# A change to a kernel

A Trainium2 kernel in Tile. Each change is traced through the code before it is run; then its result is given, and at the end why.

## The inputs

From the reference program:

~~~python
D_MODEL = 1024
BATCH = 1
SEQ = 512
DEPTH = 2
DEC_BATCH = 8
DEC_SEQ = 4
PAST_LEN = 512
PAGE_SIZE = 128
N_A_LAYERS = DEPTH // 2
N_B_LAYERS = DEPTH - N_A_LAYERS
HEAD_DIM = 64
RWKV_HEADS = D_MODEL // HEAD_DIM
DECAY_LORA = 64
AAA_LORA = 64
MV_LORA = 32
GN_EPS = 64e-5
RMS_EPS = 1e-6
ATT_HEADS = D_MODEL // HEAD_DIM
ATT_WIDTH = ATT_HEADS * HEAD_DIM
WINDOWS = (128, 512, 2048)
DILATIONS = (1, 4, 16)
N_GROUPS = len(WINDOWS)
ATT_SCALE = HEAD_DIM ** -0.5
ROPE_THETA = 10000.0
NEG_INF = -1e30
kernel_name = 'yoco_rwkv7_dilated_swa_step'
~~~

The reference program's inputs, by name, type and shape:

~~~text
x_prompt: float32 [1, 512, 1024]
x_sample: float32 [8, 4, 1024]
state_wkv: float32 [1, 8, 16, 64, 64]
state_shift: float32 [1, 8, 1024]
cache_kv_g0: float32 [8, 128, 2, 16, 64]
cache_kv_g1: float32 [8, 512, 2, 16, 64]
cache_kv_g2: float32 [8, 512, 2, 16, 64]
a_ln: float32 [1, 1024]
a_mu: float32 [1, 6, 1024]
a_w_in: float32 [1, 4, 1024, 1024]
a_w0: float32 [1, 1024]
a_w_lora_a: float32 [1, 1024, 64]
a_w_lora_b: float32 [1, 64, 1024]
a_a0: float32 [1, 1024]
a_a_lora_a: float32 [1, 1024, 64]
a_a_lora_b: float32 [1, 64, 1024]
a_v0: float32 [0, 1024]
a_v_lora_a: float32 [0, 1024, 32]
a_v_lora_b: float32 [0, 32, 1024]
a_k_k: float32 [1, 1024]
a_k_a: float32 [1, 1024]
a_r_k: float32 [1, 16, 64]
a_gn_w: float32 [1, 1024]
a_gn_b: float32 [1, 1024]
a_w_out: float32 [1, 1024, 1024]
kv_ln: float32 [1024]
w_kv: float32 [1024, 6144]
b_ln: float32 [1, 1024]
b_w_in: float32 [1, 1024, 4096]
b_w_out: float32 [1, 1024, 1024]
final_ln: float32 [1024]
~~~

## The kernel

This version passes the check below. Parts that the changes do not touch are left out, as marked.

~~~python
import numpy as np
import concourse.bass as bass
import concourse.tile as tile
from concourse import mybir
from contextlib import ExitStack
F32 = mybir.dt.float32
F32R = mybir.dt.float32r
AF = mybir.ActivationFunctionType
ALU = mybir.AluOpType
AX = mybir.AxisListType
PSUM = bass.MemoryType.PSUM
DRAM = bass.MemoryType.DRAM
P = 128
D = 1024
KT = 8
NP_ = 512
NS = 32
NT = NP_ + NS
HALF = ((0, 256), (256, 288))
H = 16
L = 64
NH = 9
NV = 3
NZ = 2
NM = 2
NB = 10
NX = 8
NRH = 5
NPT = 2
NPTB = 2
ENG = dict(ue="ss", xk="gvgvgggv", xr="vvvvvgvv", xv="ggvgggvv", xz="gggvgvvg", kp="v", al="v", rh="v", bk="g",
           w="ss", mv="vv", uv="gg", bt="s", kt="v", pr="s", ak="s", yc="s", ye="v", bo="gg", w1="ssss", tt="s")
NPU = 2
NPD = 2
BOTH = (0, 4, 5, 6, 7, 8, 11, 12, 16, 19, 21, 22, 23, 25, 26)
NQ = 4
NPC = 2
PLANB = """K00 Q01 K02 V01 Q00 s00 Q02 k00 K01 s01 x00 V00 K10 Q10 s10 K11 K12 Q11 Q12 s11 x10 V02 t00 t01 t02
# ... lines 39 to 46 left out
NBH = 8
NQK = 12
NVK = 6
NCV = 3
NDB = 2
NSB = 2
NPB = 1
NMB = 2
ENGB = dict(pt="vs", vtok="s", nat="s")
NCH = 8
NR = 2
PLAN = """H0 K0 K1 H1 H2 H3 H4 H5 K2 H6 H7 K3 K4 K5 K6 K7 X3 r0 r7 N a0 r1 a1 b0 e0 b1 e1 T0
X2 r2 r3 a3 r4 a2 r6 r5 X0 v1 v3 v0 b3 e3 M0 P0 F0 F1 F2 v2 C0 C1 b2 o1 F3 C2 C3 M1
P1 F4 F5 C4 e2 F6 C5 v4 F7 o0 C6 a5 T1 b5 o2 e5 a4 v5 M3 P3 F12 F13 C12 C7 b4 e4 T2 M2
P2 a6 b6 e6 F14 F15 o5 C13 C14 v6 a7 C15 F8 F9 F10 o4 C8 C9 F11 C10 b7 e7 M5 v7 P5 M4 P4 F16
# ... lines 62 to 65 left out
GN_EPS = 64e-5
RMS_EPS = 1e-6
DEC = 0.6065306597126334
NEG = -1e30
(P_ALN, P_MU, P_W0, P_A0, P_KK, P_KA, P_RK, P_GW, P_GB, P_KVLN, P_BLN, P_FLN) = (
    0, 1, 7, 8, 9, 10, 11, 12, 13, 14, 15, 16)
NPRM = 17
MU_R, MU_K, MU_V, MU_Z, MU_W, MU_A = 1, 2, 3, 4, 5, 6
class Kern:
    def __init__(self, tc, I, O, dbg=None, stop=None):
        self.tc, self.nc, self.I, self.O = tc, tc.nc, I, O
        self.dbg_fn = dbg
        self.stop = stop
    def dbg(self, name, ap):
        if self.dbg_fn is not None:
            self.dbg_fn(self.nc, name, ap)
    def bpair(self, name):
        t = self.bp.tile([P, 2 * NT], F32R, name=name, tag="B")
        return t[:, 0:NT], t[:, NT:2 * NT]
    def H_(self, name, dt=F32, wide=False):
        t = self.hp.tile([P, 560], dt, name=name, tag="H")
        return t if wide else t[:, 0:NT]
    def eng(self, op, i=0):
        e = ENG[op] if op in ENG else ENGB[op]
        e = e[i % len(e)]
        return {"v": self.nc.vector, "g": self.nc.gpsimd, "s": self.nc.scalar}[e]
    def mv_(self, op, out, in_, i=0):
        e = self.eng(op, i)
        (e.copy if e is self.nc.scalar else e.tensor_copy)(out, in_)
    def common(self, ctx):
        tc, nc = self.tc, self.nc
        self.cp = ctx.enter_context(tc.tile_pool(name="const", bufs=1))
        self.ident = self.cp.tile([P, P], F32, name="ident")
        nc.sync.dma_start(out=self.ident, in_=self.I["cst"][:, 0:P])
        self.prm = self.cp.tile([P, NPRM, KT], F32, name="prm")
        nc.scalar.dma_start(out=self.prm, in_=self.I["prm"])
        self.ones = self.cp.tile([P, P], F32, name="ones")
        nc.vector.memset(self.ones, 1.0)
        self.epsr = self.cp.tile([P, 3], F32, name="epsr")
# ... lines 105 to 108 left out
        self.hid = self.cp.tile([P, NT], F32, name="hid")
        self.dp = ctx.enter_context(tc.tile_pool(name="dscr", bufs=1, space=DRAM))
        self.wst = ctx.enter_context(tc.tile_pool(name="wst", bufs=2))
        self.bp = ctx.enter_context(tc.tile_pool(name="ba", bufs=NB))
        self.whl = ctx.enter_context(tc.tile_pool(name="whl", bufs=2))
    def load_w(self, src, gain=None):
        nc = self.nc
        st = self.wst.tile([P, KT, P], F32, name="wst", tag="wst")
        nc.sync.dma_start(out=st, in_=src)
        hi = self.whl.tile([P, KT, P], F32R, name="whi", tag="whi")
        lo = self.whl.tile([P, KT, P], F32R, name="wlo", tag="wlo")
# ... lines 120 to 129 left out
    def dense(self, w, xs, evac, both=False):
        nc = self.nc
        hi, lo = w
        def mm(ps, hf, kt):
            c0, n = HALF[hf]
            xh, xl = xs[kt]
            for i, (a, x) in enumerate(((hi, xh), (hi, xl), (lo, xh))):
                nc.tensor.matmul(ps[:, :n], lhsT=a[:, kt, :], rhs=x[:, c0:c0 + n], start=(kt == 0 and i == 0),
                                 stop=(kt == KT - 1 and i == 2))
        for hfs in (((0, 1),) if both else ((0,), (1,))):
            ps = {hf: self.pd.tile([P, 512], F32, name="dps", tag="d") for hf in hfs}
# ... lines 141 to 146 left out
    def split(self, src, name, eng=None):
        nc = self.nc
        hi, lo = self.xpair(name)
        nc.scalar.copy(hi, src)
        (eng or nc.vector).tensor_tensor(lo, src, hi.bitcast(F32), op=ALU.subtract)
        return hi, lo
    def sq_add(self, tot, x, kt, tmp, halves=False):
        for c0, n in HALF if halves else ((0, NT),):
            c = slice(c0, c0 + n)
            if kt == 0:
                self.nc.scalar.activation(tot[:, c], x[:, c], AF.Square)
            else:
                self.nc.scalar.activation(tmp[:, c], x[:, c], AF.Square)
                self.nc.vector.tensor_tensor(tot[:, c], tot[:, c], tmp[:, c], op=ALU.add)
    def rms(self, sq, psum, sp):
        nc = self.nc
        ps = psum("rsum")
        r = sp.tile([P, 6], F32, name="rtok", tag="sst", bufs=4)
# ... lines 165 to 178 left out
    def layer_a(self):
        tc, nc, I, O, prm = self.tc, self.nc, self.I, self.O, self.prm
        with ExitStack() as ctx:
            cp = ctx.enter_context(tc.tile_pool(name="ca", bufs=1))
            self.hp = ctx.enter_context(tc.tile_pool(name="ha", bufs=NH))
            rp = ctx.enter_context(tc.tile_pool(name="ra", bufs=NRH))
            bp = self.bp
            xp = ctx.enter_context(tc.tile_pool(name="xa", bufs=NX))
            mp = ctx.enter_context(tc.tile_pool(name="ma", bufs=NM))
            zp = ctx.enter_context(tc.tile_pool(name="za", bufs=NZ))
            np_ = ctx.enter_context(tc.tile_pool(name="na", bufs=8))
            vp = ctx.enter_context(tc.tile_pool(name="va", bufs=NV))
            sp = ctx.enter_context(tc.tile_pool(name="sa", bufs=2))
            tp = ctx.enter_context(tc.tile_pool(name="ta", bufs=1))
            self.pd = ctx.enter_context(tc.tile_pool(name="pd", bufs=NPD, space=PSUM))
            pt = ctx.enter_context(tc.tile_pool(name="pt", bufs=NPT, space=PSUM))
            pu = ctx.enter_context(tc.tile_pool(name="pu", bufs=NPU, space=PSUM))
            pc = ctx.enter_context(tc.tile_pool(name="pc", bufs=NPC, space=PSUM))
            H_ = self.H_
            sl, sv, su, sy = self.sl, self.sv, self.su, self.sy
            scr = {n: self.dp.tile([8, P, NT], F32, name="scr_" + n) for n in "krbcm"}
            rows = [self.dp.tile([4, NP_] if i else [16, NT], F32, name=f"rows{i}") for i in range(5)]
            at = [self.dp.tile([32, 64, 64], F32, name=f"at{g}") for g in range(4)]
            tt = [self.dp.tile([32, 64, 64], F32, name=f"tt{g}") for g in range(4)]
            sa = self.dp.tile([8, 8, 16, 64], F32, name="sas")
            def B_(name):
                return bp.tile([P, 2 * NT], F32, name=name, tag="B")
            def xpair(name):
                t = xp.tile([P, 2 * NT], F32R, name=name, tag="X")
                return t[:, 0:NT], t[:, NT:2 * NT]
            self.xpair = xpair
            def pv(i, kt):
                return prm[:, i, kt:kt + 1]
            def T8(n):
                return pt.tile([P, 512], F32, name=n, tag="t")
            G8 = T8
            def U8(n):
                return pu.tile([P, 512], F32, name=n, tag="u")
            def C8(n):
                return pc.tile([P, 512], F32, name=n, tag="c")
            def R_(name):
                return rp.tile([P, NT], F32, name=name, tag="R")
            def M_(name):
                return mp.tile([P, NT], F32, name=name, tag="M")
# ... lines 223 to 227 left out
            ss = cp.tile([P, KT, 8], F32, name="ss")
            nc.gpsimd.dma_start(out=ss, in_=I["ssT"])
            sel = cp.tile([P, 8, 16], F32, name="sel")
            nc.gpsimd.dma_start(out=sel, in_=I["cst"][:, 512:640])
            msk = cp.tile([P, 2, 64], F32, name="msk")
            nc.gpsimd.dma_start(out=msk, in_=I["cst"][:, 128:256])
            cblk = cp.tile([P, P], F32, name="cblk")
            nc.gpsimd.dma_start(out=cblk, in_=I["cst"][:, 256:384])
            bones = cp.tile([P, P], F32, name="bones")
            nc.gpsimd.dma_start(out=bones, in_=I["cst"][:, 384:512])
            hid = self.hid
            pr2 = cp.tile([P, 5, KT], F32, name="pr2")
# ... lines 240 to 243 left out
            omu = cp.tile([P, 6, KT], F32, name="omu")
            nc.vector.tensor_scalar(omu, prm[:, P_MU:P_MU + 6], -1.0, 1.0, op0=ALU.mult, op1=ALU.add)
            d0 = cp.tile([P, 520], F32, name="d0")
            nc.gpsimd.memset(d0, 1.0)
            nc.gpsimd.memset(d0.rearrange("p (a b) -> p a b", b=65)[:, :, 0:1], 0.0)
            plp = cp.tile([P, 8, 8], F32, name="plp")
            pls = cp.tile([P, 8, 40], F32, name="pls")
# ... lines 251 to 254 left out
            sh = cp.tile([P, KT, 9], F32, name="sh")
            xn = [None] * KT
            def norm(kt):
                t = xn[kt] = np_.tile([P, 560], F32, name="xn", tag="N")
                nc.gpsimd.memset(t[:, 0:1], 0.0)
                nc.gpsimd.tensor_copy(t[:, 513:521], ss[:, kt, :])
                for d, c, n, r in ((1, 0, NP_, bcs[0]), (521, NP_, NS, bcs[1])):
                    nc.vector.scalar_tensor_tensor(t[:, d:d + n], xt[kt][:, c:c + n], pv(P_ALN, kt), r,
                                                   op0=ALU.mult, op1=ALU.mult)
                nc.gpsimd.tensor_copy(sh[:, kt, 0:1], t[:, 512:513])
                nc.gpsimd.tensor_copy(sh[:, kt, 1:9], t[:, 545:553])
            def mix(s, kt, new=M_):
                m = new("mix")
                o = omu[:, s - P_MU, kt:kt + 1]
                nc.scalar.mul(m[:, 0:NP_], xn[kt][:, 1:513], o)
                nc.scalar.mul(m[:, NP_:NT], xn[kt][:, 521:553], o)
                nc.vector.scalar_tensor_tensor(m[:, 0:NP_], xn[kt][:, 0:NP_], pv(s, kt), m[:, 0:NP_],
                                               op0=ALU.mult, op1=ALU.add)
                nc.vector.scalar_tensor_tensor(m[:, NP_:NT], xn[kt][:, 513:545], pv(s, kt), m[:, NP_:NT],
                                               op0=ALU.mult, op1=ALU.add)
                return m
            def mixes(s):
                return [self.split(mix(s, kt), "x", self.eng("xr", kt)) for kt in range(KT)]
            W = I["wa"]
            def proj(u, xs, t):
                def evac(hf, c0, n, ps):
                    self.mv_("pr", t[:, c0:c0 + n], ps)
                self.dense(self.load_w(W[u]), xs, evac, both=u in BOTH)
                return t
            def inv_rows(d):
                n = d.shape[0] * d.shape[1] // P
                v = d.rearrange("r n -> (r n)").rearrange("(p m) -> p m", p=P)
                t = sp.tile([P, 68], F32, name="rinv", tag="rinv", bufs=1)[:, 0:n]
                nc.sync.dma_start(out=t, in_=v)
                nc.vector.reciprocal(t, t)
                nc.sync.dma_start(out=v, in_=t)
            def row_bc(j, p):
                r = rows[j]
                t = H_("rowb")[:, 0:r.shape[1]]
                for h in range(2):
                    i = 2 * p + h if j == 0 else 2 * (p % 2) + h
                    nc.sync.dma_start(out=t[64 * h:64 * h + 64], in_=r[i:i + 1, :].to_broadcast([64, r.shape[1]]))
                return t
# ... lines 298 to 304 left out
            def kproj(p):
                t = H_("kT")
                def evac(hf, c0, n, ps):
                    self.mv_("kt", t[:, c0:c0 + n], ps)
                    sq = sp.tile([P, 288], F32, name="sqk", tag="sqk")
                    nc.scalar.activation(sq[:, :n], ps, AF.Square, scale=pv(P_KK, p))
                    nc.tensor.matmul(ssp[hf][0:16, :n], lhsT=sel[:, p, :], rhs=sq[:, :n],
                                     start=(p == 0), stop=(p == 7))
# ... lines 313 to 333 left out
            def key_norms():
                rs = H_("rs")[0:16]
                for hf, (c0, n) in enumerate(HALF):
                    o = rs[:, c0:c0 + n]
                    nc.vector.tensor_scalar(o, ssp[hf][0:16, :n], 1e-24, None, op0=ALU.max)
                    nc.scalar.activation(o, o, AF.Sqrt)
                nc.sync.dma_start(out=rows[0], in_=rs)
                inv_rows(rows[0])
            AL, RH, BK, AK = ([None] * 8 for _ in range(4))
            PRE, POST = [None] * 8, [None] * 8
            def pre_a(p):
# ... lines 345 to 348 left out
                lb = sp.tile([P, P], F32, name="lb", tag="lb")
# ... lines 350 to 380 left out
            def pre_b(p):
# ... lines 382 to 386 left out
                self.eng("kp", p).tensor_tensor(kp, kp, kT[p], op=ALU.mult)
                nb = ta
                nc.vector.scalar_tensor_tensor(nb, ta, 1.0, kn, op0=ALU.add, op1=ALU.mult)
                sq = sp.tile([P, 4, NS], F32, name="sq", tag="sq")
# ... lines 391 to 396 left out
                def c64(t):
                    return t[:, 0:NP_].rearrange("p (a b) -> p a b", b=64)
# ... lines 399 to 401 left out
                self.eng("al", p).tensor_tensor(AL[p], AL[p], ppv[:, :, 0:64], op=ALU.mult)
                nc.vector.scalar_tensor_tensor(bk[:, :, 0:64], c64(nb), -0.5, ipv[:, :, 1:65], op0=ALU.mult, op1=ALU.mult)
                self.eng("bk", p).tensor_tensor(bk[:, :, 64:128], c64(kp), ipv[:, :, 1:65], op=ALU.mult)
                nc.vector.scalar_tensor_tensor(kp, rT[p], pv(P_RK, p), kp, op0=ALU.mult, op1=ALU.mult)
                self.eng("rh", p).tensor_tensor(RH[p], RH[p], ppv[:, :, 1:65], op=ALU.mult)
                gram(p)
                POST[p] = (kp, sq, st)
            def pre_e(p):
# ... lines 410 to 417 left out
                sqt = sp.tile([P, P], F32, name="sqt", tag="sqt", bufs=1)
                nc.scalar.copy(sqt, ps[:, 0:P])
                nc.sync.dma_start(out=sl.rearrange("q b h c -> (q b) (h c)")[:, p * P:(p + 1) * P], in_=sqt)
                mv = sp.tile([P, 8, 2, 8], F32, name="mv", tag="mv", bufs=1)
# ... lines 422 to 430 left out
                am = sp.tile([64, P], F32, name="am", tag="am")
# ... lines 432 to 435 left out
                amt = sp.tile([64, P], F32, name="amt", tag="am")
# ... lines 437 to 464 left out
            def tinv(g):
                a = tp.tile([P, 1024], F32, name="tA", tag="T", bufs=1)
                x = tp.tile([P, 512], F32, name="tX", tag="tX", bufs=1)
                av, x3 = a.rearrange("p (a b) -> p a b", b=32), x.rearrange("p (a b) -> p a b", b=16)
                lanes = [(q, b, slice(64 * q + 32 * b, 64 * q + 32 * b + 32), slice(32 * b, 32 * b + 32))
                         for q in range(2) for b in range(2)]
                for q, b, r, c in lanes:
# ... lines 472 to 475 left out
                tm = sp.tile([P, 144], F32, name="tT", tag="tT", bufs=1)
# ... lines 477 to 484 left out
                for q, b, r, c in lanes:
                    nc.sync.dma_start(out=tt[g][:, 32 * b + q:32 * b + 32:2, c], in_=xt[r])
            def tmerge(p):
                g = p // 2
                t = TT[p] = H_("TT")[:, 0:512].rearrange("p (c x) -> p c x", c=8)
                ab = sp.tile([P, 8, 32], F32, name="a21", tag="a21", bufs=1)
                for e in range(2):
                    l, q = slice(16 * (p % 2) + 8 * e, 16 * (p % 2) + 8 * e + 8), 64 * e
                    for b in (0, 32):
                        nc.sync.dma_start(out=t[q + b:q + b + 32, :, b:b + 32],
                                          in_=tt[g][l, b:b + 32, b:b + 32].rearrange("c s x -> s c x"))
                    nc.gpsimd.memset(t[q + 32:q + 64, :, 0:32], 0.0)
                    nc.sync.dma_start(out=ab[q + 32:q + 64], in_=at[g][l, 32:64, 0:32].rearrange("c s x -> s c x"))
                w1 = sp.tile([P, 2, 8, 32], F32, name="w1", tag="w1", bufs=1)
# ... lines 499 to 504 left out
                for c in range(8):
                    for e in range(2):
                        q = slice(64 * e, 64 * e + 32)
                        nc.tensor.matmul(pw[1][q, 32 * c:32 * c + 32], lhsT=t[q, c, 0:32],
                                         rhs=self.ident[q, q], start=True, stop=True)
                for i in range(2):
                    for e in range(2):
                        q = slice(64 * e, 64 * e + 32)
                        self.mv_("w1", w1[q, i], pw[i][q, 0:256].rearrange("p (c t) -> p c t", c=8), 2 * i + e)
                ps = U8("xps")
                for c in range(8):
                    for e in range(2):
                        q = slice(64 * e, 64 * e + 32)
                        nc.tensor.matmul(ps[q, 32 * c:32 * c + 32], lhsT=w1[q, 1, c, :], rhs=w1[q, 0, c, :],
                                         start=True, stop=True)
                for e in range(2):
                    q = slice(64 * e, 64 * e + 32)
                    self.mv_("tt", t[q, :, 32:64], ps[q, 0:256].rearrange("p (c t) -> p c t", c=8))
            TT, WW, Y = ([None] * 8 for _ in range(3))
            QQ, MV = {}, {}
            def prechain(p):
                ak, bk, rh, t = AK[p], BK[p], RH[p], TT[p]
                w = ak.rearrange("p c h x -> p (c h x)")
                WW[p] = w.rearrange("p (e c h x) -> p e c h x", e=2, c=4, h=2)
                ps = [U8("wwp") for _ in range(2)]
                for c in range(NCH):
                    e, c2 = c % 2, c // 2
                    q = slice(64 * e, 64 * e + 64)
                    for h in range(2):
                        o = 128 * c2 + 64 * h
                        for m in (0, 64):
                            nc.tensor.matmul(ps[e][m:m + 64, o:o + 64], lhsT=ak[q, c2, h, m:m + 64],
                                             rhs=t[q, 2 * c2 + h, :], start=True, stop=True)
                self.mv_("w", w[:, 0:512], ps[0])
                self.mv_("w", w[:, 512:1024], ps[1], 1)
                Y[p] = np_.tile([P, 560], F32, name="Y", tag="N")[:, 0:NT]
            RA, RB = slice(0, 64), slice(64, 128)
            def feed(p, i):
                bk, rh = BK[p], RH[p]
                pq = [U8("qvp"), U8("qbp")]
                for e in range(2):
                    c = 2 * i + e
                    for h in range(2):
                        r = slice(64 * h, 64 * h + 64)
                        for m in (0, 64):
                            nc.tensor.matmul(pq[h][m:m + 64, 64 * e:64 * e + 64], lhsT=bk[r, c, m:m + 64],
                                             rhs=rh[r, c, :], start=True, stop=True)
                for e in range(2):
                    t = 64 * (2 * i + e)
                    nc.tensor.transpose(pq[0][0:64, 256 + P * e:384 + P * e], vT[p][:, t:t + 64], self.ident)
                qq = QQ[p, i] = sp.tile([P, 2, 2, 64], F32, name="Q", tag="Q", bufs=NQ)
                for h in range(2):
                    nc.vector.tensor_tensor(qq[:, h], pq[h][:, 0:128].rearrange("p (e x) -> p e x", e=2),
                                            msk[:, None, 1, :].to_broadcast([P, 2, 64]), op=ALU.mult)
                mv = MV[p, i] = sp.tile([P, 2, 2, 64], F32, name="mv", tag="MV", bufs=NQ)
                v = pq[0][0:64, 256:512].rearrange("p (e h x) -> p e h x", e=2, h=2)
                self.mv_("mv", mv[RB, :, 0, :], v[:, :, 0, :])
                self.mv_("mv", mv[RA, :, 1, :], v[:, :, 1, :], 1)
                if i == 0:
                    nc.gpsimd.memset(mv[RA, 0, 0, :], 0.0)
                    nc.gpsimd.memset(mv[RB, 0, 1, :], 0.0)
                b2 = bk[:, 2 * i:2 * i + 2]
                nc.gpsimd.tensor_tensor(b2, b2, plp[:, p, 2 * i:2 * i + 2, None].to_broadcast([P, 2, P]), op=ALU.mult)
                for e in range(2):
                    nc.tensor.transpose(pq[1][:, 256 + P * e:384 + P * e], b2[:, e], self.ident)
                self.mv_("bt", b2.rearrange("p c x -> p (c x)"), pq[1][:, 256:512])
            def step(p, c2):
                uv = sp.tile([P, 2, 2, 64], F32, name="uv", tag="uv", bufs=2)
                mv, qq = MV[p, c2], QQ[p, c2]
                self.mv_("uv", uv[RB, :, 0, :], mv[RB, :, 0, :])
                self.mv_("uv", uv[RB, :, 1, :], mv[RA, :, 1, :], 1)
                ps = C8("cps")
                for e in range(2):
                    c, o = 2 * c2 + e, 128 * e
                    for h, r in ((0, RA), (1, RB)):
                        nc.tensor.matmul(ps[r, o:o + 64], lhsT=WW[p][:, e, c2, h, :], rhs=mv[:, e, h, :],
                                         start=(e == 0), stop=True, skip_group_check=True)
                    for h, r in ((0, RA), (1, RB)):
                        self.mv_("ue", uv[RA, e, h, :], ps[r, o:o + 64], h)
                    for h, r in ((0, RA), (1, RB)):
                        nc.tensor.matmul(ps[r, o + 64:o + 128], lhsT=BK[p][:, c, 64 * h:64 * h + 64],
                                         rhs=uv[:, e, h, :], start=False, stop=True,
                                         skip_group_check=True)
                    if c < 7:
                        nx = MV[p, c2 + e]
                        d = (nx[RA, 1 - e, 0, :], nx[RB, 1 - e, 1, :])
                    else:
                        fin = sp.tile([P, 64], F32, name="fin", tag="fin")
                        d = (fin[RA], fin[RB])
                    for h, r in ((0, RA), (1, RB)):
                        nc.vector.scalar_tensor_tensor(d[h], mv[r, e, h, :], plp[r, p, c:c + 1],
                                                       ps[r, o + 64:o + 128], op0=ALU.mult, op1=ALU.add)
                    y = 256 + 64 * e
                    for h, r in ((0, RA), (1, RB)):
                        nc.tensor.matmul(ps[r, y:y + 64], lhsT=mv[r, e, h, :], rhs=RH[p][r, c, :],
                                         start=False, stop=False, skip_group_check=True)
                    for h, r in ((0, RA), (1, RB)):
                        nc.tensor.matmul(ps[r, y:y + 64], lhsT=uv[:, e, h, :], rhs=qq[:, h, e, :],
                                         start=False, stop=True, skip_group_check=True)
                self.mv_("ye", Y[p][:, 128 * c2:128 * c2 + 128], ps[:, 256:384])
                if c2 == 3:
                    nc.sync.dma_start(out=O["wkvp"][p], in_=fin)
            def bonus(p):
                t = zp.tile([P, NT], F32, name="bsum", tag="Z")
                nc.sync.dma_start(out=t, in_=scr["b"][p])
                nc.gpsimd.tensor_copy(pls[:, p, 0:32], vT[p][:, NP_:NT])
                self.eng("bo").tensor_tensor(t, t, vT[p], op=ALU.mult)
                self.eng("bo", 1).tensor_scalar(t, t, pv(P_GB, p), None, op0=ALU.add)
                nc.gpsimd.dma_start(out=scr["c"][p], in_=t)
            def lane_values(p):
                ps = T8("vps")
                nc.tensor.transpose(ps[0:40, 0:P], pls[:, p, :], self.ident)
                svt = sp.tile([40, P], F32, name="svt", tag="svt", bufs=1)
                nc.scalar.copy(svt, ps[0:40, 0:P])
                nc.sync.dma_start(out=sv.rearrange("q h c -> q (h c)")[:, p * P:(p + 1) * P], in_=svt)
            def sample_lanes():
                q1, q2, lv = H_("q1"), H_("q2"), H_("lv")
                for j, t in enumerate((q1, q2)):
                    nc.sync.dma_start(out=t[:, 0:512].rearrange("p (q c) -> p q c", q=8),
                                      in_=sl.rearrange("q b h c -> (b h) q c")[:, 8 * j:8 * j + 8, :])
# ... lines 625 to 629 left out
                gs = sp.tile([P, 8, 8], F32, name="gs", bufs=1)
# ... lines 631 to 637 left out
                def lane(t, j):
                    return t[:, 64 * j:64 * j + 64]
                def acc(dst, a, sc):
                    nc.vector.scalar_tensor_tensor(dst, a, sc, dst, op0=ALU.mult, op1=ALU.add)
# ... lines 642 to 652 left out
            YS = cp.tile([P, 8, NS], F32, name="YS")
            ZS = cp.tile([P, 8, NS], F32, name="ZS")
            Z = [None] * 8
            normed = set()
            def gn_sample():
                for p in range(8):
                    y = sp.tile([32, P], F32, name="yt", tag="yt", bufs=1)
# ... lines 660 to 668 left out
                sq = sp.tile([P, 288], F32, name="sqs", tag="sqk")
# ... lines 670 to 697 left out
            def gn_apply(g):
                normed.add(g)
                for p in (2 * g, 2 * g + 1):
                    y = Y[p][:, 0:NP_]
                    bv = H_("bv")[:, 0:NP_]
                    nc.sync.dma_start(out=bv, in_=scr["c"][p][:, 0:NP_])
                    nrm = row_bc(1 + g, p)
                    nc.vector.tensor_tensor(y, y, nrm, op=ALU.mult)
                    nc.vector.scalar_tensor_tensor(y, y, pv(P_GW, p), bv, op0=ALU.mult, op1=ALU.add)
            def zproj(p):
                hold = p // 2 not in normed
                if hold:
                    Z[p] = zp.tile([P, NT], F32, name="zg", tag="Z")
                def evac(hf, c0, n, ps):
                    th = sp.tile([P, 288], F32, name="zth", tag="sqk")
                    t = Z[p][:, c0:c0 + n] if hold else th[:, :n]
                    nc.scalar.activation(th[:, :n], ps, AF.Tanh, scale=0.5)
                    nc.vector.scalar_tensor_tensor(t, th[:, :n], 1.0, ps, op0=ALU.add, op1=ALU.mult)
                    if hf:
                        nc.gpsimd.tensor_copy(ZS[:, p], t[:, 256:288])
                    if not hold:
                        y = Y[p][:, c0:c0 + 256]
                        nc.vector.scalar_tensor_tensor(y, y, 0.5, t[:, 0:256], op0=ALU.mult, op1=ALU.mult)
                self.dense(self.load_w(W[24 + p]), xz, evac, both=24 + p in BOTH)
            def gate(p):
                if Z[p] is not None:
                    y = Y[p][:, 0:NP_]
                    nc.vector.scalar_tensor_tensor(y, y, 0.5, Z[p][:, 0:NP_], op0=ALU.mult, op1=ALU.mult)
                nc.vector.scalar_tensor_tensor(Y[p][:, NP_:NT], YS[:, p], 0.5, ZS[:, p], op0=ALU.mult, op1=ALU.mult)
            def vproj(p):
                vT[p] = proj(16 + p, xv, vp.tile([P, NT], F32, name="vT", tag="V"))
            def zmix():
                for kt in range(KT):
                    m = mix(MU_Z, kt)
                    nc.sync.dma_start(out=scr["m"][kt], in_=m)
            xr = []
            def rproj(p):
                t = proj(8 + p, xr, R_("rT"))
                if p < NR:
                    rT[p] = t
                else:
                    nc.sync.dma_start(out=scr["r"][p], in_=t)
            def xrsplit():
                xr.extend(mixes(MU_R))
            def xvsplit():
                for kt in range(KT):
                    xv.append(self.split(mix(MU_V, kt), "x", self.eng("xv", kt)))
            def xzsplit():
                for kt in range(KT):
                    m = M_("xm")
                    nc.sync.dma_start(out=m, in_=scr["m"][kt])
                    xz.append(self.split(m, "x", self.eng("xz", kt)))
            xv, xz = [], []
            fns = dict(K=kproj, H=hidden, N=lambda p: key_norms(), r=rproj, a=pre_a, b=pre_b, e=pre_e, T=tinv, v=vproj,
                       M=tmerge, P=prechain, F=lambda j: feed(j // 4, j % 4), C=lambda j: step(j // 4, j % 4), o=bonus,
                       h=lane_values, z=zproj, g=gate, G=gn, I=gn_apply,
                       X=lambda p: (xvsplit, xzsplit, zmix, xrsplit)[p](), S=lambda p: sample_lanes(),
                       Y=lambda p: gn_sample())
# ... lines 756 to 764 left out
                def evac(hf, c0, n, ps):
                    o = ho[:, 0:NP_].rearrange("p (r i) -> p i r", r=4)
                    nc.vector.tensor_tensor(o[:, 64 * hf:64 * hf + 64, :],
                                            ps[:, 0:256].rearrange("p (i r) -> p i r", r=4),
                                            xr[:, c0:c0 + 256].rearrange("p (i r) -> p i r", r=4), op=ALU.add)
                    if hf:
                        nc.vector.tensor_tensor(ho[:, NP_:NT], ps[:, 256:288], xr[:, NP_:NT], op=ALU.add)
# ... lines 772 to 782 left out
    def layer_b(self):
        tc, nc, I, O, prm = self.tc, self.nc, self.I, self.O, self.prm
        with ExitStack() as ctx:
            cp = ctx.enter_context(tc.tile_pool(name="cb", bufs=1))
            self.hp = ctx.enter_context(tc.tile_pool(name="hb", bufs=NBH))
            self.xpair = self.bpair
            qk = ctx.enter_context(tc.tile_pool(name="qk", bufs=NQK))
            vk = ctx.enter_context(tc.tile_pool(name="vk", bufs=NVK))
            pq = ctx.enter_context(tc.tile_pool(name="pq", bufs=2))
            sp = ctx.enter_context(tc.tile_pool(name="sb", bufs=2))
            self.pd = ctx.enter_context(tc.tile_pool(name="pdb", bufs=NDB, space=PSUM))
            cv = ctx.enter_context(tc.tile_pool(name="cv", bufs=NCV))
            ps_ = ctx.enter_context(tc.tile_pool(name="psb", bufs=NSB, space=PSUM))
            pp_ = ctx.enter_context(tc.tile_pool(name="ppb", bufs=NPB, space=PSUM))
            po_ = ctx.enter_context(tc.tile_pool(name="pob", bufs=1, space=PSUM))
            pm_ = ctx.enter_context(tc.tile_pool(name="pmb", bufs=NMB, space=PSUM))
            H_ = self.H_
            cosn = cp.tile([P, NT], F32, name="cosn")
            sinn = cp.tile([P, NT], F32, name="sinn")
            mskn = cp.tile([P, 256], F32, name="mskn")
            mskp = cp.tile([P, 256], F32, name="mskp")
            mskl = cp.tile([P, 816], F32, name="mskl")
            mskd = cp.tile([P, 4], F32, name="mskd")
            fold = cp.tile([P, 16], F32, name="fold")
# ... lines 807 to 810 left out
            qd = cp.tile([P, 6, 256], F32, name="qd")
            nc.vector.memset(qd, 0.0)
            G = [cp.tile([P, NT], F32, name=f"G{p}") for p in range(8)]
            def load_h(kt):
                t = H_("hr")
                (nc.sync if kt % 2 else nc.scalar).dma_start(out=t, in_=self.hs[kt])
                return t
# ... lines 818 to 821 left out
            W = I["wb"]
            exn = [self.dp.tile([512, 4], F32, name=f"exn{p}") for p in range(8)]
            exp_ = [self.dp.tile([512, 4], F32, name=f"exp{p}") for p in range(8)]
            def tri(t):
                return t[:, 0:NP_].rearrange("p (i r) -> p r i", r=4)
            def rope(w, g, name):
                nat, swp = H_("nat"), H_("swp")
                def evac(hf, c0, n, ps):
                    self.mv_("nat", nat[:, c0:c0 + n], ps)
# ... lines 831 to 836 left out
                t = qk.tile([P, NT], F32, name=name, tag="qk")
# ... lines 838 to 845 left out
            def vproj(w, g, p):
                vt = H_("vt")
                def evac(hf, c0, n, ps):
                    hb = hbc[:, c0:c0 + n]
                    if g:
                        nc.vector.tensor_tensor(vt[:, c0:c0 + n], ps, hb, op=ALU.mult)
                    else:
                        v = "p (r i) -> p r i"
                        nc.vector.tensor_tensor(tri(vt)[:, 2 * hf:2 * hf + 2, :], ps[:, 0:256].rearrange(v, r=2),
                                                hb[:, 0:256].rearrange(v, r=2), op=ALU.mult)
                        if hf:
                            nc.vector.tensor_tensor(vt[:, NP_:NT], ps[:, 256:288], hb[:, 256:288], op=ALU.mult)
                self.dense(w, xs, evac)
                nc.sync.dma_start(out=O["vT"][g, p], in_=vt)
                ps = pm_.tile([P, 4, P], F32, name="vtp", tag="t")
                for n in range(4):
                    nc.tensor.transpose(ps[:, n], vt[:, n * P:(n + 1) * P], self.ident)
                t = vk.tile([P, 4, P], F32, name="vtok", tag="v")
                self.mv_("vtok", t, ps)
                return vt, t
            def zproj(w, p):
                zg = H_("zg")
                def evac(hf, c0, n, ps):
                    th = sp.tile([P, 288], F32, name="zth", tag="zth")
                    z = zg[:, c0:c0 + n]
                    nc.vector.tensor_tensor(z, ps, hbc[:, c0:c0 + n], op=ALU.mult)
                    nc.scalar.activation(th[:, :n], z, AF.Tanh, scale=0.5)
                    nc.vector.scalar_tensor_tensor(z, th[:, :n], 1.0, z, op0=ALU.add, op1=ALU.mult)
                self.dense(w, xs, evac)
                return zg
            def scores(st, l):
                Q, K = st["Q"], st["K"]
                stats = st["stats", l] = sp.tile([P, 4, 2, 2], F32, name=f"st{l}", tag=f"st{l}")
                for h in range(2):
                    r = slice(64 * h, 64 * h + 64)
                    if l:
                        s = self.bp.tile([P, 2 * NT], F32, name="s", tag="B")[:, 0:1024]
                        s = s.rearrange("p (b k) -> p b k", b=4)
                    else:
                        s = pq.tile([P, 4, 256], F32, name="s", tag="s")
                    st["s", l, h] = s
                    for b0 in (0, 2):
                        ps = ps_.tile([P, 2, 256], F32, name="sps", tag="s")
# ... lines 889 to 902 left out
                    nm = sp.tile([P, 4], F32, name="nm", tag="nm")
# ... lines 904 to 908 left out
            def join(st, p):
                stats = [st["stats", l] for l in range(2)]
                oth = [sp.tile([P, 4, 2, 2], F32, name=f"ot{l}", tag=f"ot{l}") for l in range(2)]
# ... lines 912 to 919 left out
                for l in range(2):
                    a, ot = stats[l], oth[l]
                    e = sp.tile([P, 2, 4, 2], F32, name=f"e{l}", tag=f"e{l}")
                    f = sp.tile([P, 2, 4, 2], F32, name=f"f{l}", tag=f"f{l}")
# ... lines 924 to 937 left out
            def attend(st, i):
                l, half, g = ((0, 1, 0), (0, 0, 0), (1, 0, 1), (1, 1, 2))[i]
                if i == 0:
                    st["o"] = po_.tile([P, 512], F32, name="ops", tag="o")
# ... lines 942 to 945 left out
                for h in range(2):
                    ps = pp_.tile([P, 4, P], F32, name="ptp", tag="p")
                    for b in range(b0, 4):
                        nc.tensor.transpose(ps[:, b], st["s", l, h][:, b, half * P:(half + 1) * P], self.ident)
                    pt = sp.tile([P, 4, P], F32, name="pt", tag="pt")
# ... lines 951 to 962 left out
            def pack_qk(p, Q):
                pp = p % 2
                for g in range(3):
                    v = qd[:, 3 * pp + g].rearrange("p (b t h) -> p t b h", t=8, h=4)
                    for hh in range(2):
                        r = slice(64 * hh, 64 * hh + 64)
                        nc.gpsimd.tensor_copy(v[r, 0:4, :, 2 * pp + hh],
                                              Q[g][r, NP_:NT].rearrange("p (t b) -> p t b", b=8))
            def pack_v(p, Vt, tk):
                pp = p % 2
                pk = sp.tile([P, 2, 3, 4, 4], F32, name="pk", tag="pk")
                for g in range(3):
                    nc.gpsimd.tensor_copy(pk[:, :, g], Vt[g][:, NP_:NT].rearrange("p (t h b) -> p h t b", t=4, h=2))
                ps = pm_.tile([P, 512], F32, name="pkp", tag="t")
                for hf in range(2):
                    nc.tensor.transpose(ps[0:48, hf * P:(hf + 1) * P], pk[:, hf].rearrange("p g t b -> p (g t b)"),
                                        self.ident)
                nc.scalar.copy(tk[:, :, pp * P:(pp + 1) * P], ps[0:48, 0:256].rearrange("p (h c) -> p h c", h=2))
            def sample_scores(q, Ks, hf):
                for _ in (0,):
                    ps1 = pm_.tile([P, 512], F32, name="sc1", tag="t")
                    ps2 = pm_.tile([P, 512], F32, name="sc2", tag="t")
                    for pp in range(2):
                        for i in range(3):
                            kc = cv.tile([P, 4, 256], F32, name="kc", tag="cv")
# ... lines 988 to 1006 left out
                    s = sp.tile([P, 816], F32, name="sl", tag="sl", bufs=1)
                    st = sp.tile([P, 6], F32, name="sst", tag="sst", bufs=4)
# ... lines 1009 to 1016 left out
                    pT = sp.tile([P, 7, P], F32, name="spT", tag="spT")
                    ps1 = pm_.tile([P, 512], F32, name="st1", tag="t")
# ... lines 1019 to 1021 left out
                    ps2 = pm_.tile([P, 512], F32, name="st2", tag="t")
# ... lines 1023 to 1028 left out
            def sample_out(q, hf, pT, st, tk):
                for _ in (0,):
                    po = pm_.tile([P, 512], F32, name="spo", tag="t")
                    for i in range(6):
                        vc = cv.tile([P, 4, 256], F32, name="vc", tag="cv")
# ... lines 1034 to 1039 left out
                    dg = sp.tile([P, 4, 64], F32, name="dg", tag="dg")
# ... lines 1041 to 1044 left out
            def sample_fold(q, dgs, zgs):
                ps = pm_.tile([P, 512], F32, name="sfo", tag="t")
                for pp in range(2):
                    o = ps[:, 32 * pp:32 * pp + 32].rearrange("p (t h b) -> p t h b", t=4, h=2)
                    for hf in range(2):
                        nc.tensor.matmul(o[:, :, hf], lhsT=dgs[hf][:, 2 * pp:2 * pp + 2].rearrange("p h c -> p (h c)"),
                                         rhs=fold.rearrange("p (t b) -> p t b", t=4), start=True, stop=True)
                    nc.vector.scalar_tensor_tensor(G[2 * q + pp][:, NP_:NT], ps[:, 32 * pp:32 * pp + 32], 0.5,
                                                   zgs[pp], op0=ALU.mult, op1=ALU.mult)
            def wt(p, i):
                return self.load_w(W[p * 10 + i], P_KVLN if i < 6 else P_BLN)
            S = [dict(K=[None] * 3, Q=[None] * 3, V=[None] * 3, Vt=[None] * 3) for p in range(8)]
            SQ = [dict(zs=[None] * 2, dg=[None] * 2) for q in range(4)]
            def tok(t):
# ... lines 1059 to 1086 left out
                elif k == "v":
                    if "tk" not in SQ[q]:
                        SQ[q]["tk"] = sp.tile([48, 2, 256], F32, name="tk", tag="tk", bufs=1)
# ... lines 1090 to 1092 left out
                elif k == "z":
                    s["z"] = zproj(wt(p, 9), p)
                    zs = SQ[q]["zs"][p % 2] = sp.tile([P, NS], F32, name="zs", tag=f"zs{p % 2}")
# ... lines 1096 to 1106 left out
                def evac(hf, c0, n, ps):
                    nc.vector.tensor_tensor(G[p][:, c0:c0 + n], ps, hr[:, c0:c0 + n], op=ALU.add)
                self.dense(w, gx, evac)
                self.sq_add(sq8, G[p], p, H_("sqo") if p else None, halves=p == 7)
            fb = self.rms(sq8, lambda n: pm_.tile([P, 512], F32, name=n, tag="t"), sp)
# ... lines 1112 to 1117 left out
    def fake(self):
        nc, I = self.nc, self.I
# ... lines 1120 to 1122 left out
        for kt in range(8):
            t = self.wst.tile([P, KT, P], F32, name="fk", tag="wst").rearrange("p a b -> p (a b)")[:, 0:NT]
# ... lines 1125 to 1136 left out
    def new_state(self):
        tc, nc, I, O = self.tc, self.nc, self.I, self.O
        sp = self.stp
        uv = sp.tile([P, 4, 64], F32, name="su_", bufs=1)
        vv = sp.tile([P, 5, 64], F32, name="sv_", bufs=1)
        bk = sp.tile([P, 8, 64], F32, name="sk_", bufs=1)
# ... lines 1143 to 1145 left out
        for i in range(16):
            s = sp.tile([P, 4, 64], F32, name="sS", tag="sS")
            t = sp.tile([P, 4, 64], F32, name="sT", tag="sT", bufs=1)
# ... lines 1149 to 1156 left out
    def body(self, only_a=False, only_b=False):
        tc, nc = self.tc, self.nc
        with ExitStack() as ctx:
            self.common(ctx)
            self.hs = self.dp.tile([KT, P, NT], F32, name="hs")
            self.sl = self.dp.tile([16, 8, 16, 64], F32, name="slanes")
            self.sv = self.dp.tile([40, 16, 64], F32, name="svs")
            self.su = self.dp.tile([P, 256], F32, name="sus")
            self.sy = self.dp.tile([4, 8, 16, 64], F32, name="sys")
# ... lines 1166 to 1171 left out
            self.stp = ctx.enter_context(tc.tile_pool(name="nst", bufs=2))
            self.layer_b()
def prep(inp):
    f = {k: np.asarray(v) for k, v in inp.items()}
    A = {}
    x = np.concatenate([f["x_prompt"][0], np.swapaxes(f["x_sample"], 0, 1).reshape(NS, D)], 0)
    def featp(a):
        return np.ascontiguousarray(np.swapaxes(a.reshape(KT, P, -1), 0, 1))
# ... lines 1180 to 1187 left out
    def units(w):
        return w.reshape(KT, P, -1, P).transpose(2, 1, 0, 3)
# ... lines 1190 to 1192 left out
    def heads(w, o):
        return w[:, o:o + D].reshape(KT, P, 8, P).transpose(2, 1, 0, 3)
    wkv, wb = f["w_kv"], f["b_w_in"][0]
    per = [heads(wkv, g * D) for g in range(3)] + [heads(wkv, (3 + g) * D) for g in range(3)]
# ... lines 1197 to 1199 left out
    c0, c1, c2 = (f[f"cache_kv_g{g}"].reshape(8, -1, 2, 4, 4, 64) for g in range(3))
# ... lines 1201 to 1265 left out
_OUTS = {"sh": (P, KT, 9), "wkvp": (8, P, 64), "wkvs": (P, 4096), "kT": (3, 8, P, NT), "vT": (3, 8, P, NT),
         "yT": (8, P, NT)}
def finish(r):
    def seq(a):
        return a[:, 0:NP_].reshape(-1, 4, 128).transpose(2, 1, 0).reshape(NP_, -1)
    def smp(a):
        return a[:, NP_:NT].reshape(-1, 4, 8).transpose(2, 1, 0)
# ... lines 1273 to 1287 left out
def kernel(**inputs):
# ... lines 1289 to 1292 left out
    for name, a in prep(inputs).items():
        a = np.ascontiguousarray(a)
        arrays[f"in_{name}"] = a
        ins[name] = nc.dram_tensor(f"in_{name}", a.shape, mybir.dt.from_np(a.dtype), kind="ExternalInput").ap()
    for name, shape in _OUTS.items():
        outs[name] = nc.dram_tensor(f"out_{name}", shape, F32, kind="ExternalOutput").ap()
# ... lines 1299 to 1303 left out
~~~

## The check

Each version is built for the chip and then run in the instruction-level simulator with its race detector on. The run must end, and the outputs must be finite and agree with the reference within bounds. A version can fail by a data race, a semaphore race, a deadlock, NaN or inf, wrong values, a read of memory that it has not written, or a refusal by the build. The simulator fills memory that was never written with NaN and refuses most reads of bytes that still belong to an earlier tile. Tile gives a tile its slot at its first write; tiles of one tag take their slots in the order in which the code first writes them, while other ready work may be reordered; a deadlock over slots is found when the kernel is built. The race detector takes semaphore waits and drains, with what follows from them, as order. Queue order serves between TensorE's matmuls and transposes, except in the row-tile case below; on another engine it does not order a compute instruction's write after an earlier compute instruction's read, whatever the distance. It also counts as data races, when nothing orders them, two engines on one PSUM bank and 32-partition quadrant, reads included; two matmuls from different row tiles of one tiling mode into one bank and quadrant; and two Pool instructions in which different Q7 cores both read or both write the same 16 partitions, the cores being counted from each operand's start partition. A wait on an engine's compute instruction covers its earlier compute instructions. Most reads of SBUF or PSUM bytes last written under another tensor's name are refused, padding included.

## Change 1, to the kernel above

~~~diff
--- before.py
+++ after.py
@@ -28,8 +28,8 @@
 NRH = 5
 NPT = 2
 NPTB = 2
-ENG = dict(ue="ss", xk="gvgvgggv", xr="vvvvvgvv", xv="ggvgggvv", xz="gggvgvvg", kp="v", al="v", rh="v", bk="g",
-           w="ss", mv="vv", uv="gg", bt="s", kt="v", pr="s", ak="s", yc="s", ye="v", bo="gg", w1="ssss", tt="s")
+ENG = dict(zz="ss", xk="gvgvgggv", xr="vvvvvgvv", xv="ggvgggvv", xz="gggvgvvg", kp="v", al="v", rh="v", bk="g",
+           w="ss", mv="ss", bt="s", kt="v", pr="s", ak="s", yc="s", ye="s", bo="gg", w1="ssss", tt="s")
 NPU = 2
 NPD = 2
 BOTH = (0, 4, 5, 6, 7, 8, 11, 12, 16, 19, 21, 22, 23, 25, 26)
@@ -520,41 +520,41 @@
                 for e in range(2):
                     q = slice(64 * e, 64 * e + 32)
                     self.mv_("tt", t[q, :, 32:64], ps[q, 0:256].rearrange("p (c t) -> p c t", c=8))
-            TT, WW, Y = ([None] * 8 for _ in range(3))
-            QQ, MV = {}, {}
+            TT, WT, Y = ([None] * 8 for _ in range(3))
+            YZ, MV = {}, {}
+            RA, RB = slice(0, 64), slice(64, 128)
+            RH2 = (RA, RB)
             def prechain(p):
-                ak, bk, rh, t = AK[p], BK[p], RH[p], TT[p]
+                ak, t = AK[p], TT[p]
                 w = ak.rearrange("p c h x -> p (c h x)")
-                WW[p] = w.rearrange("p (e c h x) -> p e c h x", e=2, c=4, h=2)
+                WT[p] = w.rearrange("p (e c x) -> p e c x", e=2, c=4)
                 ps = [U8("wwp") for _ in range(2)]
                 for c in range(NCH):
                     e, c2 = c % 2, c // 2
                     q = slice(64 * e, 64 * e + 64)
-                    for h in range(2):
-                        o = 128 * c2 + 64 * h
-                        for m in (0, 64):
-                            nc.tensor.matmul(ps[e][m:m + 64, o:o + 64], lhsT=ak[q, c2, h, m:m + 64],
-                                             rhs=t[q, 2 * c2 + h, :], start=True, stop=True)
+                    for h, r in enumerate(RH2):
+                        o = P * c2
+                        nc.tensor.matmul(ps[e][r, o:o + P], lhsT=t[q, 2 * c2 + h, :], rhs=ak[q, c2, h, :],
+                                         start=True, stop=True)
                 self.mv_("w", w[:, 0:512], ps[0])
                 self.mv_("w", w[:, 512:1024], ps[1], 1)
                 Y[p] = np_.tile([P, 560], F32, name="Y", tag="N")[:, 0:NT]
-            RA, RB = slice(0, 64), slice(64, 128)
             def feed(p, i):
-                bk, rh = BK[p], RH[p]
+                bk, rh, w = BK[p], RH[p], WT[p]
                 pq = [U8("qvp"), U8("qbp")]
                 for e in range(2):
                     c = 2 * i + e
-                    for h in range(2):
-                        r = slice(64 * h, 64 * h + 64)
+                    for h, r in enumerate(RH2):
                         for m in (0, 64):
-                            nc.tensor.matmul(pq[h][m:m + 64, 64 * e:64 * e + 64], lhsT=bk[r, c, m:m + 64],
+                            o = m if h == 0 else 64 - m
+                            nc.tensor.matmul(pq[h][o:o + 64, 64 * e:64 * e + 64], lhsT=bk[r, c, m:m + 64],
                                              rhs=rh[r, c, :], start=True, stop=True)
                 for e in range(2):
                     t = 64 * (2 * i + e)
                     nc.tensor.transpose(pq[0][0:64, 256 + P * e:384 + P * e], vT[p][:, t:t + 64], self.ident)
-                qq = QQ[p, i] = sp.tile([P, 2, 2, 64], F32, name="Q", tag="Q", bufs=NQ)
+                x = YZ[p, i] = sp.tile([P, 2, 2, P], F32, name="yz", tag="Q", bufs=NQ)
                 for h in range(2):
-                    nc.vector.tensor_tensor(qq[:, h], pq[h][:, 0:128].rearrange("p (e x) -> p e x", e=2),
+                    nc.vector.tensor_tensor(x[:, :, h, 0:64], pq[h][:, 0:128].rearrange("p (e x) -> p e x", e=2),
                                             msk[:, None, 1, :].to_broadcast([P, 2, 64]), op=ALU.mult)
                 mv = MV[p, i] = sp.tile([P, 2, 2, 64], F32, name="mv", tag="MV", bufs=NQ)
                 v = pq[0][0:64, 256:512].rearrange("p (e h x) -> p e h x", e=2, h=2)
@@ -567,41 +567,42 @@
                 nc.gpsimd.tensor_tensor(b2, b2, plp[:, p, 2 * i:2 * i + 2, None].to_broadcast([P, 2, P]), op=ALU.mult)
                 for e in range(2):
                     nc.tensor.transpose(pq[1][:, 256 + P * e:384 + P * e], b2[:, e], self.ident)
-                self.mv_("bt", b2.rearrange("p c x -> p (c x)"), pq[1][:, 256:512])
+                b = pq[1][:, 256:512].rearrange("p (e h x) -> p e h x", e=2, h=2)
+                self.mv_("bt", x[:, :, 0, 64:128], b[:, :, 0, :])
+                self.mv_("bt", x[RA, :, 1, 64:128], b[RB, :, 1, :])
+                self.mv_("bt", x[RB, :, 1, 64:128], b[RA, :, 1, :])
+                for e in range(2):
+                    for h, r in enumerate(RH2):
+                        nc.tensor.matmul(pq[h][:, P * e:P * e + P], lhsT=w[r, e, i, :], rhs=x[r, e, h, :],
+                                         start=True, stop=True)
+                for h, r in enumerate(RH2):
+                    o = RH2[1 - h]
+                    v = pq[h][:, 0:256].rearrange("p (e x) -> p e x", e=2)
+                    nc.vector.tensor_tensor(x[o, :, h, :], v[o], x[o, :, h, :], op=ALU.add)
+                    nc.vector.tensor_tensor(x[r, :, h, 0:64], v[r, :, 0:64], rh[r, 2 * i:2 * i + 2, :], op=ALU.add)
+                    self.mv_("zz", x[r, :, h, 64:128], v[r, :, 64:128], h)
             def step(p, c2):
-                uv = sp.tile([P, 2, 2, 64], F32, name="uv", tag="uv", bufs=2)
-                mv, qq = MV[p, c2], QQ[p, c2]
-                self.mv_("uv", uv[RB, :, 0, :], mv[RB, :, 0, :])
-                self.mv_("uv", uv[RB, :, 1, :], mv[RA, :, 1, :], 1)
+                mv, x = MV[p, c2], YZ[p, c2]
                 ps = C8("cps")
                 for e in range(2):
-                    c, o = 2 * c2 + e, 128 * e
-                    for h, r in ((0, RA), (1, RB)):
-                        nc.tensor.matmul(ps[r, o:o + 64], lhsT=WW[p][:, e, c2, h, :], rhs=mv[:, e, h, :],
+                    c, o = 2 * c2 + e, 64 * e
+                    for h, r in enumerate(RH2):
+                        nc.tensor.matmul(ps[r, o:o + 64], lhsT=x[:, e, h, 64:128], rhs=mv[:, e, h, :],
                                          start=(e == 0), stop=True, skip_group_check=True)
-                    for h, r in ((0, RA), (1, RB)):
-                        self.mv_("ue", uv[RA, e, h, :], ps[r, o:o + 64], h)
-                    for h, r in ((0, RA), (1, RB)):
-                        nc.tensor.matmul(ps[r, o + 64:o + 128], lhsT=BK[p][:, c, 64 * h:64 * h + 64],
-                                         rhs=uv[:, e, h, :], start=False, stop=True,
-                                         skip_group_check=True)
                     if c < 7:
                         nx = MV[p, c2 + e]
                         d = (nx[RA, 1 - e, 0, :], nx[RB, 1 - e, 1, :])
                     else:
                         fin = sp.tile([P, 64], F32, name="fin", tag="fin")
                         d = (fin[RA], fin[RB])
-                    for h, r in ((0, RA), (1, RB)):
-                        nc.vector.scalar_tensor_tensor(d[h], mv[r, e, h, :], plp[r, p, c:c + 1],
-                                                       ps[r, o + 64:o + 128], op0=ALU.mult, op1=ALU.add)
-                    y = 256 + 64 * e
-                    for h, r in ((0, RA), (1, RB)):
-                        nc.tensor.matmul(ps[r, y:y + 64], lhsT=mv[r, e, h, :], rhs=RH[p][r, c, :],
-                                         start=False, stop=False, skip_group_check=True)
-                    for h, r in ((0, RA), (1, RB)):
-                        nc.tensor.matmul(ps[r, y:y + 64], lhsT=uv[:, e, h, :], rhs=qq[:, h, e, :],
+                    for h, r in enumerate(RH2):
+                        nc.vector.scalar_tensor_tensor(d[h], mv[r, e, h, :], plp[r, p, c:c + 1], ps[r, o:o + 64],
+                                                       op0=ALU.mult, op1=ALU.add)
+                    y = 128 + 64 * e
+                    for h, r in enumerate(RH2):
+                        nc.tensor.matmul(ps[r, y:y + 64], lhsT=mv[:, e, h, :], rhs=x[:, e, h, 0:64],
                                          start=False, stop=True, skip_group_check=True)
-                self.mv_("ye", Y[p][:, 128 * c2:128 * c2 + 128], ps[:, 256:384])
+                self.mv_("ye", Y[p][:, 128 * c2:128 * c2 + 128], ps[:, 128:256])
                 if c2 == 3:
                     nc.sync.dma_start(out=O["wkvp"][p], in_=fin)
             def bonus(p):
~~~

### Trace

1. The diff, hunk by hunk.
- `ENG`: `ue` and `uv` go, `zz="ss"` is added, `mv` and `ye` move from VectorE to ScalarE.
- `prechain`: operands swapped, output `ps[e][r, o:o + P]`, view `WT` is `[P, 2, 4, 128]`; tag "u".
- `feed`, first part: `pq[h]` partition halves swapped for h=1; tile `x` (tag "Q") grows to `[P, 2, 2, 128]`.
- `feed`, second part: three `bt` copies into `x[..., 64:128]`, four new matmuls into `pq[h][:, 0:256]`, two adds and one `zz` copy per head.
- `step`: `uv` and the `ue` copies go; state matmuls into `ps[r, 0:128]`, output matmuls into `ps[r, 128:256]`; tag "c".

2. `ENG` keys. The printed calls use w, mv, bt, zz, ye, all present. The only printed users of `ue`, `uv`, `WW`, `QQ` were in the replaced code. `gram` and `pre_e` are partly left out.

3. SBUF space, bytes per partition. Tag "Q" was 2·2·64·4 = 1024 × `NQ` 4 = 4096; now 2048 × 4 = 8192. Tag "uv" frees 1024 × 2 = 2048. Net growth is 2048 bytes in pool `sa`. The total cannot be formed, since several allocations are left out. The printed large pools give about 44K (ba) + 35K (xa) + 20K (ha) + 18K (na) + 24K (weights) + 11K + 15K before `sa`, `ca` and `ta`, so layer A sits high and the margin is unknown. PSUM pools are unchanged: 2+2+2+2 = 8 banks.

4. `prechain`. `lhsT=t[q, 2*c2+h, :]` is [64, 64], `rhs=ak[q, c2, h, :]` is [64, 128] (the old code sliced it `m:m + 64` for m 0 and 64), output [64, 128] at partitions `r`. Row tile `q` follows e, and so does the bank `ps[e]`: one row tile per bank. c=0 writes `ps[0]` columns 0:128, c=7 writes `ps[1]` 384:512; both banks are fully written on both halves before the copies. `start=True` clears bits only, and nothing accumulates. The copies overwrite `ak` after the matmuls read it, a dependency on one tile that Tile tracks.

5. Algebra of `W`. Old: `WW[m, x] = Σs ak[s, m] T[s, x]`, and u = WWᵀ·mv. For h=0, `mv` holds the state on RA and V on RB; for h=1, V on RA and the state on RB. So `ak`'s 128 columns are already ordered to match per head. New: `WT[r, e, c2] = [x, m]`, the transpose, head h on partitions r. Index `w[r, e, i, :]` is chunk 2i+e, matching `ps[e]` column `P*c2`.

6. Layout of `x`. Old output: y = S₀ᵀrh + [u; V]ᵀ qq, with `qq` rows 0:64 the b part and 64:128 the k part. State: diag·S₀ + BKᵀ[u; V]. Substituting u: y = mvᵀ(WW·qq_b + [rh on state rows; qq_k on V rows]). For h=0 the b part lies on RA = r and the k part on RB = o. For h=1, `o = 64 - m` puts b on RB = r and k on RA = o. The `bt` copies do the same: `b[RB, :, 1]` (k rows) to `x[RA]`, `b[RA, :, 1]` to `x[RB]`. The new matmul gives v[m, :] = Σx WT[x, m]·x[r][x, :]. Rows o get `v[o] + x[o]`; rows r get `v + rh` in 0:64 and bare `v` in 64:128. This equals the substitution.

7. The mask. `msk[:, None, 1, :]` is applied over all 128 partitions, while h=1 now has its halves swapped. Do the two halves of `msk[:, 1]` agree? The constant is built in left-out lines. By the recurrence, r at time t meets both b and k at s ≤ t, so one inclusive triangle serves both parts; the equality itself is not printed.

8. Who writes `x` before reads? Columns 0:64: the masked multiply, all partitions, both h. Columns 64:128: three copies covering h=0 all, h=1 RA and RB. The matmuls then read only written bytes. `x[r]` is overwritten after TensorE reads it, a cross-engine dependency on the tile. `rh[r, 2i:2i+2, :]` is [64, 2, 64], matching `v[r, :, 0:64]`.

9. Operand legality. Each new `tensor_tensor` has one PSUM and one SBUF input, inside the one-PSUM-input rule of the Trainium skill, "PSUM — Partial Sum Buffer"; the inputs start at the same partition. The ScalarE copies from PSUM 64:128 to SBUF 0:64, and `mv[RB] <- v[0:64]`, shift partitions by 64. The removed `ue` copy `uv[RA] <- ps[RB]` was that shift downward on ScalarE; the upward one is new to ScalarE, from a start of 0 to 64, both quadrant aligned.

10. Row tiles in `pq`. Gram matmuls: row tile r into `pq[h]`, one per bank. New matmuls: K=64 at r, M=128, into `pq[h]`: h=0 row tile 0 to `pq[0]`, h=1 row tile 64 to `pq[1]`, same for e=0 and 1. The transposes use all 128 rows, another tiling mode. Moreover the new matmuls wait on the multiply and the `bt` copies, which waited on the last transposes, so all earlier TensorE writes are finished. Across reuse of a "u" slot, the release depends on readers that waited on the writers.

11. Two engines on one bank. `pq[0]`: VectorE multiply, ScalarE `mv` copies, then matmuls into 0:256. The matmul reads `x` written by the multiply and by `bt`; against the `mv` copies it meets them in one tile, `pq[0]`, where Tile serializes same-bank pairs of two engines. Afterwards VectorE reads `v[r, :, 0:64]` and ScalarE reads `v[r, :, 64:128]`, same bank and quadrants, which the skill's PSUM page calls a collision if concurrent. Both lie in one tile, and Tile serializes same-bank pairs of two engines within a tensor. The same closes `ye` on ScalarE against the VectorE state update in `ps`.

12. Row tiles in `step`. All matmuls now contract 128 rows; the K=64 pair at RA and RB is gone. Outputs differ by column tile only.

13. Written bits in `step`. e=0: `start=True` per h clears the bank on that half's two quadrants and writes 0:64. Output e=0 goes to 128:192, state e=1 to 64:128, output e=1 to 192:256, each with `start=False` on cleared columns, each written once: overwrite. `ye` reads 128:256, fully written.

14. State chain. c2=0, e=0 writes `MV[p,0][RA,1,0]`, `[RB,1,1]`; e=1 writes `MV[p,1][.,0,.]`; c=7 writes `fin`. The first state comes from the memsets at i=0. Every `mv[:, e, h]` read has both halves written.

15. Slot lifetimes. `x` lives from `feed` to `step`, as `qq` did, with 4 slots. `bk` now dies in `feed`, earlier than before. `feed` newly needs `WT[p]`; the printed plan has P0 before F0, P1 before F4, P3 before F12, P2 before F8, P4 before F16; later lines are left out. `pq` now waits on `prechain`, which took its two "u" slots earlier in code order and does not depend on `feed`, so no cycle forms.

16. Weighing. No certain fault was found. The open risks, in order met: 2 KiB more SBUF in a full layout (build), the unprinted rest of the plan, the unprinted mask halves. The riskiest new access is the VectorE and ScalarE read pair on `pq[h]`, closed by both being views of one `U8` tile, which Tile serializes per bank. The forecast is a pass.

Verdict before the run: it passes the check (chance of passing: 66 in 100).

### Result

The version passed the check.

## Why change 1 passed

A near version failed with a data race:

~~~text
PsumBankConflict: PSUM bank conflict (core 0): PE WRITE(wwp_2371) and the earlier PE WRITE(wwp_2371) both use PSUM bank 5, partitions 0-31, and nothing orders them: the earlier instruction is PE instruction #1164 and engine PE is only synchronized with PE instructions through #1157. PSUM collision: two Tensor Engine matmuls from different row tiles (stationary operands at SBUF partitions 0 and 64, tiling mode 64x64) write the same PSUM bank quadrant (partitions 0-63 and 0-63) without ordering. The PE array runs different row tiles of one tiling mode concurrently; on trn2 this is NRT error 1004 (PSUM_COLLISION) at 4 or more fp32 columns per matmul and silently wrong sums at 1-2 columns.
[cut]
~~~

From that version to this one:

~~~diff
--- before.py
+++ after.py
@@ -527,5 +527,6 @@
             def prechain(p):
                 ak, t = AK[p], TT[p]
-                w = WT[p] = ak.rearrange("p c h x -> p (c h x)").rearrange("p (c x) -> p c x", c=8)
+                w = ak.rearrange("p c h x -> p (c h x)")
+                WT[p] = w.rearrange("p (e c x) -> p e c x", e=2, c=4)
                 ps = [U8("wwp") for _ in range(2)]
                 for c in range(NCH):
@@ -533,9 +534,9 @@
                     q = slice(64 * e, 64 * e + 64)
                     for h, r in enumerate(RH2):
-                        o = P * (c % 4)
-                        nc.tensor.matmul(ps[c // 4][r, o:o + P], lhsT=t[q, 2 * c2 + h, :], rhs=ak[q, c2, h, :],
+                        o = P * c2
+                        nc.tensor.matmul(ps[e][r, o:o + P], lhsT=t[q, 2 * c2 + h, :], rhs=ak[q, c2, h, :],
                                          start=True, stop=True)
-                self.mv_("w", w[:, 0:4].rearrange("p c x -> p (c x)"), ps[0])
-                self.mv_("w", w[:, 4:8].rearrange("p c x -> p (c x)"), ps[1], 1)
+                self.mv_("w", w[:, 0:512], ps[0])
+                self.mv_("w", w[:, 512:1024], ps[1], 1)
                 Y[p] = np_.tile([P, 560], F32, name="Y", tag="N")[:, 0:NT]
             def feed(p, i):
@@ -573,5 +574,5 @@
                 for e in range(2):
                     for h, r in enumerate(RH2):
-                        nc.tensor.matmul(pq[h][:, P * e:P * e + P], lhsT=w[r, 2 * i + e, :], rhs=x[r, e, h, :],
+                        nc.tensor.matmul(pq[h][:, P * e:P * e + P], lhsT=w[r, e, i, :], rhs=x[r, e, h, :],
                                          start=True, stop=True)
                 for h, r in enumerate(RH2):
~~~

The easiest place to break was the bank choice in `prechain`. The stationary operand `lhsT=t[q, 2 * c2 + h, :]` starts at partition 0 or 64 according to `e = c % 2`, so chunks alternate between two 64x64 row tiles. The rule is in the message and in the Trainium skill, "PSUM — Partial Sum Buffer": matmuls from different row tiles of one tiling mode must not write one bank and quadrant unordered, and TensorE queue order does not cover them. The two agree.

The near version wrote `ps[c // 4][r, o:o + P]`. Chunks 0 to 3 shared `ps[0]`, so c=0 (row tile 0) and c=1 (row tile 64), both with h=0, wrote partitions 0-63 of one bank in different columns. That is likely the pair named: `wwp`, stationary operands at partitions 0 and 64, output partitions 0-63 and 0-63.

This version writes `ps[e][r, o:o + P]` with `o = P * c2`. The bank follows the row tile, as `ps[e]` did in the original kernel. The view `"p (e c x) -> p e c x"` and the read `w[r, e, i, :]` then find chunk 2i+e at bank e, column 128·i. The new `feed` matmuls keep the same rule through `pq[h]` with `lhsT=w[r, ...]`. On the chip: not run.

The trace in hindsight. The forecast was right. Step 4 decided it: row tile `q` and bank `ps[e]` both follow e, the line the near version lacked. Steps 5 and 10 closed the matching index and the row tiles in `pq[h]`. Steps 2, 3, 7 and 15 rested on left-out lines. The pass settles those doubts for the simulator: the net 2048 bytes per partition fit, the swapped halves under `msk[:, None, 1, :]` give values within bounds, the unprinted plan builds, and the upward partition shift on ScalarE of step 9 is accepted. Step 16 ranked the two-engine reads of `pq[h]` riskiest; the near run points to `prechain`.

To carry over. Then check that the SBUF view read later uses the same chunk order.
